# A change to a kernel

A Trainium2 kernel in Tile for eight cores. Each change is traced through the code before it is run; then its result is given, and at the end why.

## The inputs

From the reference program:

~~~python
D_MODEL = 2048
BATCH = 1
SEQ = 256
DEPTH = 1
DEC_BATCH = 1
DEC_SEQ = 256
PAST_LEN = 128
HEAD_DIM = 128
NA_HEADS = 8
GQA_Q_HEADS = 8
GQA_KV_HEADS = 2
GRID_W = 64
NA_ROWS_MAX = 8
NA_COLS = 16
NA_QCOL_BLOCK = 16
NA_KCOL_BLOCK = NA_QCOL_BLOCK + NA_COLS
Q_BLOCK = 128
ROPE_THETA = 10000.0
PLE_DIM = 256
D_FF = -(-8 * D_MODEL // (3 * 256)) * 256
RMS_EPS = 1e-6
NEG_INF = -1e30
NA_WIDTH = NA_HEADS * HEAD_DIM
GQA_Q_WIDTH = GQA_Q_HEADS * HEAD_DIM
GQA_KV_WIDTH = GQA_KV_HEADS * HEAD_DIM
IN_COLS = 3 * NA_WIDTH + GQA_Q_WIDTH + 2 * GQA_KV_WIDTH + 2 * D_MODEL
kernel_name = "hybrid_natten_gqa_sandwich_encoder"
_drawn_inputs = setup_float32
def setup_float32(seed: int = 0) -> dict:
    key = jax.random.key(0)
    ks = jax.random.split(key, 24)
    f32 = jnp.float32
    def w(k, shape, fan_in):
        return jax.random.normal(k, shape, f32) * fan_in ** -0.5
    def gain(k, shape):
        return 1.0 + 0.1 * jax.random.normal(k, shape, f32)
    return {
        "x_prompt": jax.random.normal(ks[0], (BATCH, SEQ, D_MODEL), f32),
        "x_sample": jax.random.normal(ks[1], (DEC_BATCH, DEC_SEQ, D_MODEL), f32),
        "p_prompt": jax.random.normal(ks[2], (DEPTH, BATCH, SEQ, PLE_DIM), f32),
        "p_sample": jax.random.normal(ks[3], (DEPTH, DEC_BATCH, DEC_SEQ, PLE_DIM), f32),
        "g_pre_mix": gain(ks[4], (DEPTH, D_MODEL)),
        "w_in": w(ks[5], (DEPTH, D_MODEL, IN_COLS), D_MODEL),
        "rpb": 0.1 * jax.random.normal(ks[6], (DEPTH, NA_HEADS, 2 * NA_ROWS_MAX - 1, 2 * NA_COLS - 1), f32),
        "g_q": gain(ks[7], (DEPTH, HEAD_DIM)),
        "g_k": gain(ks[8], (DEPTH, HEAD_DIM)),
        "w_branch_a": w(ks[9], (DEPTH, NA_WIDTH, D_MODEL), NA_WIDTH),
        "w_branch_b": w(ks[10], (DEPTH, GQA_Q_WIDTH, D_MODEL), GQA_Q_WIDTH),
        "w_out": w(ks[11], (DEPTH, D_MODEL, D_MODEL), D_MODEL),
        "g_post_mix": gain(ks[12], (DEPTH, D_MODEL)),
        "g_pre_ffn": gain(ks[13], (DEPTH, D_MODEL)),
        "w_ffn_in": w(ks[14], (DEPTH, D_MODEL, 2 * D_FF), D_MODEL),
        "w_ffn_out": w(ks[15], (DEPTH, D_FF, D_MODEL), D_FF),
        "g_post_ffn": gain(ks[16], (DEPTH, D_MODEL)),
        "w_ple": w(ks[17], (DEPTH, PLE_DIM, D_MODEL), PLE_DIM),
        "w_ple_gate": w(ks[18], (DEPTH, D_MODEL, D_MODEL), D_MODEL),
        "g_ple": gain(ks[19], (DEPTH, D_MODEL)),
    }
def setup_float32(seed=0):
    import zlib
    import numpy as np
    out = dict(_drawn_inputs(seed))
    spreads = {}
    factors = {}
    for name, (base, spread) in spreads.items():
        noise = np.random.default_rng([zlib.crc32(name.encode()), seed]).standard_normal(out[name].shape)
        drawn = base * np.exp(spread * noise) if base else spread * noise
        out[name] = __import__('jax').numpy.asarray(drawn.astype(out[name].dtype))
    for name, factor in factors.items():
        out[name] = (out[name] * factor).astype(out[name].dtype)
    return out
def setup_inputs():
    return {k: jnp.asarray(v).astype(jnp.bfloat16) for k, v in setup_float32(0).items()}
~~~

## The kernel

This version passes the check below. Parts that the changes do not touch are left out, as marked.

~~~python
import math
from contextlib import ExitStack, contextmanager
import ml_dtypes
import numpy as np
from concourse import mybir
import concourse.bass as bass
A = mybir.AluOpType
F = mybir.ActivationFunctionType
AX = mybir.AxisListType
BF = mybir.dt.bfloat16
F32 = mybir.dt.float32
G = [list(range(8))]
D = 2048
EPS = 1e-6
SCALE = 1.0 / math.sqrt(128.0)
def input_shard_spec():
    c = ("core_a", "core_b", "hbm")
    spec = {n: (None, None, c) for n in ("w_branch_a", "w_branch_b", "w_out", "w_ffn_out", "w_ple", "w_ple_gate")}
    for n in ("g_post_mix", "g_post_ffn", "g_ple"):
        spec[n] = (None, c)
    return spec
def rope_tables():
    t = np.arange(256)
    inv = 10000.0 ** (-np.arange(0, 64, 2, dtype=np.float32) / 64.0)
    cos, sin = [], []
    for pos in (t // 64, t % 64):
        ang = pos.astype(np.float32)[:, None] * inv[None, :]
        cos += [np.cos(ang), np.cos(ang)]
        sin += [-np.sin(ang), np.sin(ang)]
    return np.concatenate(cos + sin, axis=1).astype(np.float32)
def na_mask():
    qc = (np.arange(128) % 64)[:, None]
    kc = np.arange(64)[None, :]
    cs = np.clip(qc - 8, 0, 48)
    return np.where((kc >= cs) & (kc < cs + 16), 0.0, -1e30).astype(np.float32)
def kernel(tc, ins, outs):
    nc = tc.nc
    pid = nc.partition_id()
    V, S, P, T = nc.vector, nc.scalar, nc.gpsimd, nc.tensor
    SYNC = mybir.DependencyInfo(mybir.DependencyClass.Sync, mybir.DependencyReason.DATA)
# ... lines 41 to 50 left out
    with (
        tc.sbuf_pool(name="wp", bufs=1) as wp,
        tc.sbuf_pool(name="cp", bufs=1) as cp,
        tc.tile_pool(name="dr", bufs=1, space=bass.MemoryType.DRAM) as dr,
# ... lines 55 to 58 left out
    ):
        es = ExitStack()
        tp = ep = es.enter_context(tc.sbuf_pool(name="ep", bufs=2))
        def last_send():
            return next(i for i in reversed(nc.cur_bb.bb.instructions)
                        if i.engine == mybir.EngineType.Pool and "Broadcast" in type(i).__name__)
        def hold(stream):
            tc.hold_ready_signals(G, last_send(), stream=stream)
        def mm():
            return pmm.tile([128, 2, 256], F32, name="mm")
        chain = []
        def wload(out, in_, depth=4, after=None):
            i = nc.sync.dma_start(out=out, in_=in_)
            if len(chain) >= depth:
                tc.add_manual_dep(i.ins, chain[-depth].ins.name, SYNC, reason="throttle")
            if after is not None:
                tc.add_manual_dep(i.ins, after.ins.name, SYNC, reason="throttle")
            chain.append(i)
        es2 = ExitStack()
        es2.enter_context(tc.manual_schedule(engines={mybir.EngineType.PE, mybir.EngineType.DVE, mybir.EngineType.Activation}))
        idb = cp.tile([128, 128], BF, name="idb")
        S.dma_start(out=idb[:], in_=c_idb[:, :])
        grow = cp.tile([32, 128], BF, name="grow")
        S.dma_start(out=grow[0:16, :], in_=ins["g_pre_mix"][0].rearrange("(k p) -> k p", p=128))
        S.dma_start(out=grow[16:32, :], in_=ins["g_pre_ffn"][0].rearrange("(k p) -> k p", p=128))
        idf = cp.tile([128, 128], F32, name="idf")
        P.dma_start(out=idf[:], in_=c_idf[:, :])
        grow2 = cp.tile([4, 128], BF, name="grow2")
        P.dma_start(out=grow2[0:2, :], in_=ins["g_post_mix"][0].rearrange("(k p) -> k p", p=128))
        P.dma_start(out=grow2[2:4, :], in_=ins["g_post_ffn"][0].rearrange("(k p) -> k p", p=128))
        z = ep.tile([7, 128], BF, name="z", bufs=1)
        V.memset(z[:], 0.0)
        def bc_load(name, src, n):
            t = cp.tile([128, n], BF, name=name)
            a = src[0:1, :]
            P.dma_start(out=t[:], in_=bass.AP(a.tensor, a.offset, [[0, 128], [1, n]]))
            return t
        xin = (ins["x_prompt"][0], ins["x_sample"][0])
        xtok = []
        for s in range(2):
            xt_ = wp.tile([128, 2, D], BF, name=f"xtok{s}", tag="ag", bufs=3)
            xtok.append(xt_)
        def xload(s, t):
            wload(xtok[s][:, t, :], xin[s][t * 128:(t + 1) * 128, :])
        wi = ins["w_in"][0]
        def wsl(c0, n):
            return wi[:, bass.ds(c0, n)].rearrange("(k p) n -> p k n", p=128)
        wqkv = wp.tile([128, 16, 768], BF, name="wqkv", tag="wq_fa")
        c1 = wp.tile([128, 16384], BF, name="c1", tag="c1")
# ... lines 108 to 124 left out
        wpl = wp.tile([128, 2, 256], BF, name="wpl")
        gple = cp.tile([128, 256], BF, name="gple")
# ... lines 127 to 129 left out
        r1 = wp.tile([128, 32, 256], BF, name="r1", tag="r1")
# ... lines 131 to 135 left out
        wf = wp.tile([128, 16, 1408], BF, name="wf")
        wfi = ins["w_ffn_in"][0]
        def wf_load(dst, c0, n, k, nk, depth=3, after=None):
            wload(wf[:, k:k + nk, dst:dst + n],
                  wfi[k * 128:(k + nk) * 128, bass.ds(pid * 704 + c0, n)].rearrange("(k p) n -> p k n", p=128), depth, after)
# ... lines 141 to 146 left out
        def wf_load2(k0, k1, after=None):
            for k in range(k0, k1, 2):
                wf_load(256, 256, 256, k, 2, 2, after)
                wf_load(1024, 5632 + 256, 256, k, 2, 2, after)
        wf_load2(0, 4)
        c2 = wp.tile([128, 16384], BF, name="c2", tag="c1")
# ... lines 153 to 155 left out
        wfo = wp.tile([128, 44, 256], BF, name="wfo", tag="r1")
        def wfo_load(after):
            wfov = ins["w_ffn_out"][0].rearrange("(r f) n -> r f n", f=704)
            for j in range(5):
                for h in range(2):
                    wload(wfo[:, j * 8 + 4 * h:j * 8 + 4 * h + 4, :],
                          wfov[4 * h:4 * h + 4, j * 128:(j + 1) * 128, :].rearrange("r p n -> p r n"), 2, after)
            wrest = wfov[:, 640:704, :].rearrange("(m two) p n -> two p m n", two=2)
            for h in range(2):
                wload(wfo[64 * h:64 * h + 64, 40:44, :], wrest[h], 2, after)
            for k in range(0, 16, 4):
                wload(wpg[:, k:k + 4, :], wpgr[:, k:k + 4, :], 2)
        P.dma_start(out=z[:, 48:79], in_=ins["rpb"][0].rearrange("h a b -> (h a) b")[bass.ds(pid * 15 + 4, 7), :])
        ropek = ep.tile([128, 1, 256], F32, name="ropek", bufs=1)
        P.dma_start(out=ropek[:, 0, :], in_=c_rope[bass.ds((pid % 2) * 128, 128), :])
        sel = cp.tile([128, 2], F32, name="sel")
# ... lines 172 to 174 left out
        cb = ep.tile([128, 576], F32, name="cb", bufs=1)
# ... lines 176 to 178 left out
        rep = dr.tile([7, 64, 128], BF, name="rep")
        P.dma_start(out=rep[:], in_=z[:].rearrange("p (o f) -> p o f", o=1).to_broadcast([7, 64, 128]))
        ones = cp.tile([128, 1], BF, name="ones")
        V.memset(ones[:], 1.0)
        mh = cp.tile([128, 2], F32, name="mh")
        P.memset(mh[:], -0.5)
        gT = cp.tile([128, 36], F32, name="gT")
        gpm = cp.tile([128, 2], F32, name="gpm")
        warm = ep.tile([128, 256], BF, name="warm", tag="gtmp")
        V.memset(warm[:], 1.0)
        pw = pst.tile([128, 256], F32, name="st")
        for _ in range(18):
            T.matmul(pw[:], warm[:, 0:128], warm[:], start=True, stop=True)
        pg = ptr.tile([128, 1024], BF, name="tr")
        T.transpose(pg[:, 0:32], grow[:], idb[0:32, 0:32])
        V.tensor_copy(gT[:, 0:32], pg[:, 0:32])
        def post_gains():
            pg = ptr.tile([128, 1024], BF, name="tr")
            T.transpose(pg[:, 0:4], grow2[:], idb[0:4, 0:4])
            V.tensor_copy(gT[:, 32:36], pg[:, 0:4])
            V.tensor_scalar(out=gpm[:], in0=gT[:, 32:34], scalar1=0.5, scalar2=None, op0=A.mult)
        def rstd(dst, ss, n, scale):
            m = tp.tile([128, 2], F32, name="rs_m")
            V.tensor_scalar(out=m[:, 0:n], in0=ss, scalar1=scale, scalar2=EPS, op0=A.mult, op1=A.add)
            return P.tensor_tensor(out=dst, in0=m[:, 0:n], in1=mh[:, 0:n], op=A.pow)
        def bcast(r, name, dt=F32):
            ps = pst.tile([128, 256], F32, name="st")
            for t in range(2):
                T.matmul(ps[:, t * 128:(t + 1) * 128], r[:, t:t + 1].to_broadcast([128, 128]), idf[:], start=True, stop=True)
            o = tp.tile([128, 256], dt, name=name)
            V.tensor_copy(o[:], ps[:])
            return o
        xT = wp.tile([128, 16, 512], BF, name="xT")
        rs0 = cp.tile([128, 4], F32, name="rs0")
        rb0 = [None, None]
        ss4 = [tp.tile([128, 2, 2], F32, name="ss4") for _ in range(2)]
        def x_sq(s, t, hs=(0, 1)):
            for h in hs:
                junk = tp.tile([128, D // 2], BF, name="junk", bufs=1)
                S.activation(out=junk[:], in_=xtok[s][:, t, h * 1024:(h + 1) * 1024], func=F.Square,
                             accum_out=ss4[s][:, h, t:t + 1])
        xps = {}
        def x_tr(s, t):
            xps[s, t] = []
            for h in range(2):
                ps = (ptr, patt)[t].tile([128, 8, 128], BF, name=("tr", "att")[t])
                for k in range(8):
                    kk = h * 8 + k
                    T.transpose(ps[:, k, :], xtok[s][:, t, kk * 128:(kk + 1) * 128], idb[:])
                c = slice((2 * s + t) * 128, (2 * s + t + 1) * 128)
                V.tensor_tensor(out=xgT[:, h * 8:h * 8 + 8, c], in0=ps[:],
                                in1=gT[:, h * 8:h * 8 + 8].rearrange("p (k o) -> p k o", o=1).to_broadcast([128, 8, 128]),
                                op=A.mult)
                xps[s, t].append(ps)
        def x_cp(s, t):
            c = slice((2 * s + t) * 128, (2 * s + t + 1) * 128)
            for h in range(2):
                S.copy(xT[:, h * 8:h * 8 + 8, c], xps[s, t][h][:])
        def x_rs(s):
            ss = tp.tile([128, 2], F32, name="ssx")
            V.tensor_tensor(out=ss[:], in0=ss4[s][:, 0, :], in1=ss4[s][:, 1, :], op=A.add)
            return rstd(rs0[:, 2 * s:2 * s + 2], ss[:], 2, 1.0 / D)
        def rbc(s):
            o = ep.tile([128, 256], F32, name=f"rb0_{s}", bufs=1)
            ps = pst.tile([128, 256], F32, name="st")
            for t in range(2):
                T.matmul(ps[:, t * 128:(t + 1) * 128], rs0[:, 2 * s + t:2 * s + t + 1].to_broadcast([128, 128]), idf[:],
                         start=True, stop=True)
            V.tensor_copy(o[:], ps[:])
            rb0[s] = o
        tg = cp.tile([128, 2, 2, 512], BF, name="tg")
        def b2(ap):
            return ap.rearrange("p (o f) -> p o f", o=1).to_broadcast([128, 2, 256])
        def gate_mm(ps, gi, s, c):
            for k in range(16):
                T.matmul(ps[:, c, :], wg[:, k, gi * 256 + c * 128:gi * 256 + (c + 1) * 128],
                         xgT[:, k, s * 256:(s + 1) * 256], start=(k == 0), stop=(k == 15))
        def gate_t(ps, s, t, h):
            for k in range(8 * h, 8 * h + 8):
                for c in range(2):
                    T.matmul(ps[:, c, t * 128:(t + 1) * 128], wg[:, k, c * 128:(c + 1) * 128],
                             xgT[:, k, (2 * s + t) * 128:(2 * s + t + 1) * 128],
                             start=(k == 0 and c == 0 and t == 0), stop=(k == 15), skip_group_check=True)
        def gate_fin(ps, gi, s):
            t_ = tp.tile([128, 2, 256], BF, name="gtmp")
            V.tensor_tensor(out=t_[:], in0=ps[:], in1=b2(rb0[s][:]), op=A.mult)
            S.activation(out=tg[:, gi, :, s * 256:(s + 1) * 256], in_=t_[:], func=F.Tanh, scale=0.5)
        xsel = ep.tile([128, 16, 128], BF, name="xsel", tag="x4k", bufs=1)
        rsel = ep.tile([128, 2], F32, name="rsel", bufs=1)
        ga0, ga1 = mm(), mm()
        x_sq(0, 0)
        x_tr(0, 0)
# ... lines 271 to 295 left out
        def rope_tab(tab, g, n):
            C, Sn = tab[:, :, 0:128], tab[:, :, 128:256]
            gb = g[:].rearrange("p (o f) -> p o f", o=1).to_broadcast([128, n, 128])
            P.tensor_tensor(out=C, in0=C, in1=gb, op=A.mult)
            for t in range(n):
                sv = Sn[:, t, :].rearrange("p (a b c) -> p a b c", a=2, b=2)
                gv = g[:].rearrange("p (a b c) -> p a b c", a=2, b=2)
                for b in range(2):
                    P.tensor_tensor(out=sv[:, :, b, :], in0=sv[:, :, b, :], in1=gv[:, :, 1 - b, :], op=A.mult)
            return C, Sn
        def norm_rope(src, n, r, C, Sn, out):
            ss = tp.tile([128, 2], F32, name="ssq")
            jk = tp.tile([128, 128], BF, name="jk")
            for t in range(n):
                S.activation(out=jk[:], in_=src[:, t, :], func=F.Square, scale=r[:, t:t + 1], accum_out=ss[:, t:t + 1])
            t1 = tp.tile([128, 2, 128], F32, name="rt1", bufs=1)
            t2 = tp.tile([128, 2, 128], F32, name="rt2", bufs=1)
            V.tensor_tensor(out=t1[:, 0:n], in0=src, in1=C, op=A.mult)
            fac = tp.tile([128, 2], F32, name="fac")
# ... lines 315 to 322 left out
            def fin():
                V.tensor_tensor(out=fac[:, 0:n], in0=fac[:, 0:n], in1=r, op=A.mult)
                for t in range(n):
                    V.tensor_scalar(out=out[:, t, :], in0=t1[:, t, :], scalar1=fac[:, t:t + 1], scalar2=None, op0=A.mult)
# ... lines 327 to 329 left out
        with tc.issue_after(pow_b.ins):
            bt = ep.tile([128, 2, 256], BF, name="bt", bufs=1)
            for h in range(2):
                for t in range(2):
                    src = bass.AP(rep.tensor, rep[:].offset + (3 - 2 * t - h) * 8192 + 63, [[127, 64], [8192, 4], [1, 64]])
                    P.dma_start(out=bt[64 * h:64 * h + 64, t, :].rearrange("p (a b) -> p a b", a=4), in_=src)
        pkv = mm()
        for k in range(16):
            T.matmul(pkv[:, 0, :], xsel[:, k, :], wqkv[:, k, 512:768], start=(k == 0), stop=(k == 15))
        rbc(1)
        gate_fin(ga1, 0, 1)
        kvp = ep.tile([128, 2, 128], BF, name="kvp", bufs=1)
        kn = ep.tile([128, 2, 128], BF, name="kn", tag="at")
        vt = ep.tile([128, 2, 128], BF, name="vt", tag="at")
        rv = ep.tile([128, 1], F32, name="rv", bufs=1)
# ... lines 345 to 351 left out
        with tc.issue_after(pow_k.ins):
            ptok = ep.tile([128, 4, 256], BF, name="ptok", tag="junk", bufs=1)
            for s, n in enumerate(("p_prompt", "p_sample")):
                P.dma_start(out=ptok[:, 2 * s:2 * s + 2, :], in_=ins[n][0, 0].rearrange("(t p) f -> p t f", p=128))
        qk = ep.tile([128, 2, 2, 256], BF, name="qk", bufs=1)
        def qk_mm(ps, s, i, k0, k1):
            for k in range(k0, k1):
                T.matmul(ps[:, i, :], wqkv[:, k, i * 128:(i + 1) * 128], xgT[:, k, s * 256:(s + 1) * 256],
                         start=(k == 0), stop=(k == 15))
        def qk_fin(ps, s):
            V.tensor_tensor(out=qk[:, s, :, :], in0=ps[:], in1=b2(rb0[s][:]), op=A.mult)
        qps = mm()
        qk_mm(qps, 0, 0, 0, 16)
        kfin()
        qk_mm(qps, 0, 1, 0, 16)
        qk_fin(qps, 0)
        qps = mm()
        qk_mm(qps, 1, 0, 0, 16)
        pk = ptr.tile([128, 1024], BF, name="tr")
# ... lines 371 to 374 left out
        kvall = ep.tile([128, 8, 2, 128], BF, name="kvall", tag="x4k", bufs=1)
# ... lines 376 to 378 left out
        kvs = ep.tile([128, 4, 2, 128], BF, name="kvs", bufs=1)
        va = ep.tile([128, 4, 128], BF, name="va", bufs=1)
        qn = ep.tile([128, 4, 128], BF, name="qn", bufs=1)
        qbT = ep.tile([128, 2, 256], BF, name="qbT", bufs=1)
        def vq(s):
            ps = mm()
            for t in range(2):
                tt = 2 * s + t
                for k in range(16):
                    T.matmul(ps[:, t, :], xgT[:, k, tt * 128:(tt + 1) * 128], wqkv[:, k, 256:512],
                             start=(k == 0), stop=(k == 15))
            return ps
        def vq_fin(ps, s):
            for t in range(2):
                S.mul(va[:, 2 * s + t, :], ps[:, t, 0:128], rs0[:, 2 * s + t:2 * s + t + 1])
            norm_rope(ps[:, :, 128:256], 2, rs0[:, 2 * s:2 * s + 2], Cq, Sq, qn[:, 2 * s:2 * s + 2, :])[1]()
        def qtr(s):
            pq = ptr.tile([128, 1024], BF, name="tr")
            for t in range(2):
                T.transpose(pq[:, t * 128:(t + 1) * 128], qn[:, 2 * s + t, :], idb[:])
            V.tensor_copy(qbT[:, s, :], pq[:, 0:256])
        biasm = ep.tile([128, 2, 256], F32, name="biasm", bufs=1)
        def scores(s, kind):
            ps = patt.tile([128, 2, 256], F32, name="att")
# ... lines 403 to 408 left out
            mx = tp.tile([128, 2], F32, name="mx")
            nm = tp.tile([128, 2], F32, name="nm")
            if kind == 0:
                sc = tp.tile([128, 2, 256], F32, name="f512")
# ... lines 413 to 418 left out
            pe = tp.tile([128, 2, 256], BF, name="pe")
            sm = tp.tile([128, 2], F32, name="sm")
# ... lines 421 to 424 left out
        def norm_p(st):
            pe, sm = st
            V.reciprocal(sm[:], sm[:])
            for t in range(2):
                V.tensor_scalar(out=pe[:, t, :], in0=pe[:, t, :], scalar1=sm[:, t:t + 1], scalar2=None, op0=A.mult)
        def p_tr(st):
            pe = st[0]
            pt = ptr.tile([128, 1024], BF, name="tr")
            for kt in range(2):
                for t in range(2):
                    T.transpose(pt[:, kt * 256 + t * 128:kt * 256 + (t + 1) * 128], pe[:, t, kt * 128:(kt + 1) * 128], idb[:])
            pT = tp.tile([128, 2, 256], BF, name="pT")
            V.tensor_copy(pT[:].rearrange("p a b -> p (a b)"), pt[:, 0:512])
            return pT
        STR = ("A", "B")
        def agtile(name):
            return wp.tile([128, 8, 2, 256], BF, name=name, tag="ag", bufs=3)
        atall = [agtile("atall0"), agtile("atall1")]
        def pv(s, kind, pT):
            po = patt.tile([128, 2, 256], F32, name="att")
            for kt in range(2):
                v = va[:, 2 * s + kt, :] if kind == 0 else kvs[:, 2 * s + kt, 1, :]
                T.matmul(po[:, 0, :], v, pT[:, kt, :], start=(kt == 0), stop=(kt == 1))
            at = tp.tile([128, 256], BF, name="at", tag="at")
            S.copy(at[:], po[:, 0, :])
            full = atall[s]
            with tc.collective(replica_groups=G, shared_outs=[full[:, :, kind, :]], sems=1, stream=f"at{s}{kind}") as cc:
                inc = cc.remote_dma_broadcast_einops(full[:, :, kind, :], at[:], remote_sem=cc.sems[0],
                                                     repeat="R p f -> S p R f")
                cc.wait_inc(cc.sems[0], inc, acquire=[full[:, :, kind, :]])
        eT = cp.tile([128, 4, 256], BF, name="eT")
        def e_mm(s):
            pp = ptr.tile([128, 2, 512], BF, name="tr")
            for t in range(2):
                for k in range(2):
                    T.transpose(pp[:, k, t * 128:(t + 1) * 128], ptok[:, 2 * s + t, k * 128:(k + 1) * 128], idb[:])
            pT2 = tp.tile([128, 2, 256], BF, name="pT")
            V.tensor_copy(pT2[:], pp[:, :, 0:256])
            return pT2
        def e_fin(s, pT2):
            ps = mm()
            for t in range(2):
                for k in range(2):
                    T.matmul(ps[:, t, :], pT2[:, k, t * 128:(t + 1) * 128], wpl[:, k, :], start=(k == 0), stop=(k == 1))
            S.copy(eT[:, 2 * s:2 * s + 2, :], ps[:])
        def branch_mm(ps, s, br):
            for c in range(2):
                for r in range(8):
                    T.matmul(ps[:, c, :], wba[:, br * 8 + r, c * 128:(c + 1) * 128], atall[s][:, r, br, :],
                             start=(r == 0), stop=(r == 7))
# ... lines 475 to 487 left out
        vq_fin(vps, 1)
        gb = mm()
        gate_mm(gb, 1, 0, 0)
        pv(0, 0, pT)
# ... lines 492 to 500 left out
        gate_fin(gb, 1, 0)
        gb = mm()
        gate_mm(gb, 1, 1, 0)
        gq1 = scores(1, 1)
        pT = p_tr(gq0)
        norm_p(gq1)
        pe0 = e_mm(0)
        psA = mm()
        branch_mm(psA, 0, 0)
        pv(0, 1, pT)
# ... lines 511 to 517 left out
        pre = ep.tile([128, 1], BF, name="pre", bufs=1)
# ... lines 519 to 521 left out
        pre2 = lp.tile([128, 1], BF, name="pre2", bufs=1)
        eg = lp.tile([128, 4, 256], BF, name="eg", bufs=1)
        hloc = lp.tile([128, 2, 512], F32, name="hloc", bufs=1)
        mmc = [0]
        def mm5():
            mmc[0] += 1
            if mmc[0] % 5 in (2, 4):
                return patt.tile([128, 2, 256], F32, name="att")
            return mm()
        def hook(hooks, key):
            if key in hooks:
                hooks[key]()
        mall = []
        for s in range(2):
# ... lines 536 to 543 left out
            u = tp.tile([128, 2, 256], F32, name="f512")
            V.scalar_tensor_tensor(out=u[:], in0=tg[:, 0, :, ts], scalar=1.0, in1=ps[:], op0=A.add, op1=A.mult)
            m2 = tp.tile([128, 2, 256], BF, name="m2")
            with tc.collective(replica_groups=G, shared_outs=[full[:]], sems=2, stream=f"m{s}") as cc:
                for c in range(2):
# ... lines 549 to 552 left out
                    u2 = tp.tile([128, 256], F32, name="u2", tag="gs", bufs=2)
# ... lines 554 to 560 left out
        def bk(ap, n):
            return ap.rearrange("p (o f) -> p o f", o=1).to_broadcast([128, n, 256])
        def send(cc, i, dst, src):
            inc = cc.remote_dma_broadcast_einops(dst, src, remote_sem=cc.sems[i], repeat="R p f -> S p R f")
            cc.wait_inc(cc.sems[i], inc, acquire=[dst])
        class Stat:
            def __init__(self, s, name, scale=1.0 / D):
                self.s, self.name, self.scale = s, name, scale
            def mm(self, sq, cc=None, sem=0):
                ps = pst.tile([128, 256], F32, name="st")
                for t in range(2):
                    for c in range(2):
                        T.matmul(ps[:, t:t + 1], sq[:, c, t * 128:(t + 1) * 128], ones[:], start=(c == 0), stop=(c == 1))
                o = tp.tile([128, 2], F32, name="stl")
                self.cp = V.tensor_copy(o[:], ps[:, 0:2])
                if cc is None:
                    self.send(o)
                else:
                    send(cc, sem, self.rec[:], o[:])
            def alloc(self):
                self.rec = tp.tile([128, 8, 2], F32, name="strec", bufs=4)
            def send(self, o):
                self.alloc()
                with tc.collective(replica_groups=G, shared_outs=[self.rec[:]], sems=1, stream="s" + STR[self.s]) as cc:
                    send(cc, 0, self.rec[:], o[:])
            def red(self):
                sm = tp.tile([128, 2], F32, name="stsum")
                V.reduce_sum(sm[:], self.rec[:].rearrange("p r t -> p t r"), axis=AX.X)
                self.r = tp.tile([128, 2], F32, name="str")
                self.pow = rstd(self.r[:], sm[:], 2, self.scale)
            def bc(self):
                ps = ptr.tile([128, 512], F32, name="tr")[:, 0:256]
                for t in range(2):
                    T.matmul(ps[:, t * 128:(t + 1) * 128], self.r[:, t:t + 1].to_broadcast([128, 128]), idf[:],
                             start=True, stop=True)
                return ps
        class Sandwich:
            def __init__(self, s, gcol, sqs, name):
                self.s, self.gcol, self.sqs, self.name = s, gcol, sqs, name
                self.pay = tp.tile([128, 2, 256], BF, name="pay")
                self.sq = tp.tile([128, 2, 256], BF, name="sq")
                self.full = agtile(f"{name}all{s}")
                self.st = Stat(s, name)
            def sqc(self, ps, c):
                self.mmps = ps
                S.activation(out=self.sq[:, c, :], in_=ps[:, 0, :], func=F.Square, scale=self.sqs)
            def pay_c(self, c):
                if self.name == "mix" and self.s and c:
                    S.mul(self.pay[:, c, :], self.mmps[:, 0, :], self.gcol[:, c:c + 1])
                else:
                    V.tensor_scalar(out=self.pay[:, c, :], in0=self.mmps[:, 0, :], scalar1=self.gcol[:, c:c + 1], scalar2=None,
                                    op0=A.mult)
                send(self.cc, c, self.full[:, :, c, :], self.pay[:, c, :])
            def c0(self, ps):
                self.sqc(ps, 0)
                self.st.alloc()
                self.cm = tc.collective(replica_groups=G, shared_outs=[self.full[:], self.st.rec[:]], sems=3, stream=f"x{self.s}")
                self.cc = self.cm.__enter__()
                self.pay_c(0)
                if self.name == "mix" and self.s == 0:
                    hold("x1")
            def c1(self, ps):
                self.sqc(ps, 1)
            def stat_mm(self):
                self.st.mm(self.sq, self.cc, 2)
                self.pay_c(1)
                self.cm.__exit__(None, None, None)
                if self.name == "mix":
                    for n in (("sA", "f0", "g0"), ("sB", "f1", "g1"))[self.s]:
                        hold(n)
                if self.name == "y" and self.s == 1:
                    hold("z")
            def red(self):
                self.st.red()
            def bc(self):
                self.ps = self.st.bc()
                self.rbb = tp.tile([128, 256], BF, name="rbb")
                V.tensor_copy(self.rbb[:], self.ps)
            def views(self, c, r0, n, t=None):
                t0, nt = (0, 256) if t is None else (t * 128, 128)
                ts = slice(self.s * 256 + t0, self.s * 256 + t0 + nt)
                return (self.full[:, r0:r0 + n, c, t0:t0 + nt],
                        xT[:, :, ts].rearrange("p (r c) f -> p r c f", c=2)[:, r0:r0 + n, c, :])
            def cmul(self, c, r0, n, t=None):
                fv, xv = self.views(c, r0, n, t)
                rb = self.rbb[:] if t is None else self.rbb[:, t * 128:(t + 1) * 128]
                V.tensor_tensor(out=fv, in0=fv, in1=rb.rearrange("p (o f) -> p o f", o=1).to_broadcast([128, n, rb.shape[-1]]),
                                op=A.mult)
            def cadd(self, c, r0, n, t=None):
                fv, xv = self.views(c, r0, n, t)
                V.tensor_tensor(out=xv, in0=xv, in1=fv, op=A.add)
            def chunk(self, c, r0, n, par=1):
                self.cmul(c, r0, n)
                self.cadd(c, r0, n)
                self.cg(c, r0, n, par)
            def cg(self, c, r0, n, par=1):
                fv, xv = self.views(c, r0, n)
                if self.name == "mix":
                    for i in range(n):
                        k = 2 * (r0 + i) + c
                        if i % 2 == par:
                            V.tensor_scalar(out=fv[:, i, :], in0=xv[:, i, :], scalar1=gT[:, 16 + k:17 + k], scalar2=None,
                                            op0=A.mult)
                        else:
                            S.mul(fv[:, i, :], xv[:, i, :], gT[:, 16 + k:17 + k])
            def local(self):
                ts = slice(self.s * 256, (self.s + 1) * 256)
                yg = tp.tile([128, 2, 256], F32, name="yg")
                V.tensor_tensor(out=yg[:], in0=self.pay[:], in1=bk(self.ps, 2), op=A.mult)
                self.last = V.tensor_tensor(out=hloc[:, :, ts], in0=hloc[:, :, ts], in1=yg[:], op=A.add)
        KSEQ = list(range(0, 16, 2)) + list(range(1, 16, 2))
        def sq_h(s):
            sq = tp.tile([128, 2, 256], BF, name="sq")
            S.activation(out=sq[:], in_=hloc[:, :, s * 256:(s + 1) * 256], func=F.Square)
            return sq
        def wout(s, sw, hooks):
            for c in range(2):
                ps = mm5()
                for i, k in enumerate(KSEQ):
                    hook(hooks, (c, i))
                    T.matmul(ps[:, 0, :], wo[:, k, c * 128:(c + 1) * 128], mall[s][:, k // 2, k % 2, :],
                             start=(i == 0), stop=(i == 15))
                (sw.c0, sw.c1)[c](ps)
        sa = Sandwich(0, gpm, 0.5, "mix")
        wout(0, sa, {})
        sb = Sandwich(1, gpm, 0.5, "mix")
        wout(1, sb, {(0, 5): lambda: (sa.stat_mm(), wf_load2(4, 16, sa.st.cp), sa.red()),
                         (1, 8): lambda: sa.bc()})
        sa.cmul(0, 0, 1)
        sa.cmul(0, 1, 1)
        sa.cadd(0, 0, 1)
        sa.cadd(0, 1, 1)
        sa.cg(0, 0, 1, 0)
        sa.cg(0, 1, 1)
        sa.cmul(0, 2, 2)
        sb.stat_mm()
        sa.cadd(0, 2, 2)
        sa.cmul(0, 4, 4)
        sa.cg(0, 2, 2)
        sa.cadd(0, 4, 4)
        sa.cmul(1, 0, 4)
        sa.cg(0, 4, 4)
        sa.cadd(1, 0, 4)
        sb.red()
        sa.cmul(1, 4, 4)
        sa.cg(1, 0, 4)
        sa.cadd(1, 4, 4)
        sa.cg(1, 4, 4)
        sa.local()
        for k in range(0, 16, 8):
            wf_load(512, 512, 192, k, 8, 3)
        for k in range(0, 16, 8):
            wf_load(1280, 5632 + 512, 128, k, 8, 3)
            wf_load(704, 5632 + 640, 64, k, 8, 3)
        wfo_load(sa.last)
        sqa = sq_h(0)
        r2 = [Stat(0, "r2"), Stat(1, "r2")]
        r2b = [None, None]
        def r2_bc(s):
            ps = r2[s].bc()
            r2b[s] = tp.tile([128, 256], F32, name="r2b")
            V.tensor_copy(r2b[s][:], ps)
        fall = []
        def ffn_in(s, sw, hooks):
            def rhs(k):
                return sw.full[:, k // 2, k % 2, :]
            fa = fB if s else wp.tile([128, 44, 256], BF, name="fall0", tag="wq_fa")[:]
            fr = tp.tile([64, 8, 256], BF, name="fr", bufs=1)
            fall.append(fa)
            fl = tp.tile([128, 5, 256], BF, name="fl", bufs=1)
            fs = tp.tile([64, 256], BF, name="fs", bufs=1)
            def lhs(gu, j, k):
                return wf[:, k, gu * 768 + j * 128:gu * 768 + (j + 1) * 128]
            def evac(cc, j, psg, psu, dst, n):
                gs = tp.tile([128, 256], BF, name="gs")
                V.tensor_tensor(out=gs[0:n], in0=psg, in1=r2b[s][0:n], op=A.mult)
                sl = tp.tile([128, 256], BF, name="sl")
                S.activation(out=sl[0:n], in_=gs[0:n], func=F.Silu)
                us = tp.tile([128, 256], BF, name="us")
                V.tensor_tensor(out=us[0:n], in0=psu, in1=r2b[s][0:n], op=A.mult)
                V.tensor_tensor(out=dst, in0=sl[0:n], in1=us[0:n], op=A.mult)
                if j < 5:
                    send(cc, j % 2 if j < 2 else j - 2, fa[:, j * 8:(j + 1) * 8, :], fl[:, j, :])
                else:
                    send(cc, 3, fr[:], fs[:])
            def evj(cc, j):
                evac(cc, j, pss[j][:, 0, :], pss[j][:, 1, :], fl[:, j, :], 128)
            def jmm(j, gu):
                if gu == 0:
                    pss.append(mm5())
                for k in range(16):
                    T.matmul(pss[j][:, gu, :], lhs(gu, j, k), rhs(k), start=(k == 0), stop=(k == 15))
            pss = [mm5(), mm5()]
            for i, k in enumerate(KSEQ):
                hook(hooks, ("k", i))
                for j in range(2):
                    for gu in range(2):
                        T.matmul(pss[j][:, gu, :], lhs(gu, j, k), rhs(k), start=(i == 0 and gu == 0), stop=(i == 15),
                                 skip_group_check=True)
            hook(hooks, "pair")
            jmm(2, 0)
            jmm(2, 1)
            hook(hooks, "2b")
            with tc.collective(replica_groups=G, shared_outs=[fa[:, 0:16, :]], sems=2, stream=f"f{s}") as cc:
                evj(cc, 0)
                hook(hooks, "e0")
                evj(cc, 1)
            hook(hooks, "e1")
            jmm(3, 0)
            hook(hooks, "3a")
            jmm(3, 1)
            hook(hooks, "3b")
            with tc.collective(replica_groups=G, shared_outs=[fa[:, 16:40, :], fr[:]], sems=4, stream=f"g{s}") as cc:
                evj(cc, 2)
                jmm(4, 0)
                evj(cc, 3)
                hook(hooks, "4a")
                jmm(4, 1)
                hook(hooks, "4b")
                ps = mm5()
                for k in range(16):
                    T.matmul(ps[:, 0, :], wf[:, k, 640:768], rhs(k), start=(k == 0), stop=(k == 15))
                evj(cc, 4)
                evac(cc, 5, ps[0:64, 0, :], ps[64:128, 0, :], fs[:], 64)
            hook(hooks, "end")
            frv = fr[:].rearrange("p (m two) f -> p two m f", two=2)
            def rest():
                for h in range(2):
                    V.tensor_copy(fa[64 * h:64 * h + 64, 40:44, :], frv[:, h, :, :])
            return rest
        sqb = []
        hooks = {("k", 12): lambda: sb.bc(),
                 ("k", 14): lambda: (r2[0].mm(sqa), sb.chunk(0, 0, 4)),
                 "pair": lambda: (r2[0].red(), sb.chunk(0, 4, 4), sb.chunk(1, 0, 4)),
                 "2b": lambda: r2_bc(0),
                 "e0": lambda: (sb.local(), sqb.append(sq_h(1))),
                 "3b": lambda: r2[1].mm(sqb[0]),
                 "4a": lambda: sb.chunk(1, 4, 4),
                 "4b": lambda: r2[1].red()}
        rest0 = ffn_in(0, sa, hooks)
        P.tensor_tensor(out=eg[:], in0=eT[:], in1=bk(gple[:], 4), op=A.mult)
        rest1 = ffn_in(1, sb, {("k", 8): lambda: r2_bc(1), "e1": rest0})
        S.activation(out=pre2[:], in_=ones[:], func=F.Sigmoid)
        def ffn_out(s, sw, hooks):
            for c in range(2):
                ps = mm5()
                for kt in range(44):
                    hook(hooks, (c, kt))
                    T.matmul(ps[:, 0, :], wfo[:, kt, c * 128:(c + 1) * 128], fall[s][:, kt, :], start=(kt == 0), stop=(kt == 43))
                (sw.c0, sw.c1)[c](ps)
        ya = Sandwich(0, gT[:, 34:36], 1.0, "y")
        ffn_out(0, ya, {(0, 38): rest1})
        def h_y():
            ya.bc()
            ya.chunk(0, 0, 4)
            ya.chunk(0, 4, 4)
        def h_y1():
            ya.chunk(1, 0, 4)
            ya.chunk(1, 4, 4)
        yb = Sandwich(1, gT[:, 34:36], 1.0, "y")
        ffn_out(1, yb, {(0, 5): lambda: (ya.stat_mm(), ya.red()), (0, 28): h_y, (1, 2): h_y1})
        yb.stat_mm()
        yb.red()
        class Ple:
            def __init__(self, s, ps):
                self.s = s
                self.ps = ps
            def mm(self, i0, n, ts=(0, 1)):
                s = self.s
                for i in range(i0, i0 + n):
                    k = KSEQ[i]
                    for t in ts:
                        T.matmul(self.ps[t][:, 0, :], xT[:, k, s * 256 + t * 128:s * 256 + (t + 1) * 128], wpg[:, k, :],
                                 start=(i == 0), stop=(i == 15))
            def alloc(self):
                s = self.s
                self.th = tp.tile([128, 2, 256], BF, name="th", tag="pay")
                self.z = tp.tile([128, 2, 256], BF, name="z", tag="sq")
                self.zg = tp.tile([128, 2, 256], BF, name="zg", tag="m2")
                self.o = tp.tile([128, 2], F32, name="stl")
                self.rec = tp.tile([128, 2, 8], F32, name="strec", bufs=4)
                self.sm = tp.tile([128, 2], F32, name="stsum")
                self.r = tp.tile([128, 2], F32, name="str")
                self.dg = tp.tile([128, 2, 128], BF, name="dg")
                self.full = agtile(f"oall{s}")
                fl = self.full[:].rearrange("p r c f -> p (r c f)")
                self.fo = fl.rearrange("p (t q f) -> p t q f", t=2, q=4)
                self.foR = fl.rearrange("p (t r f) -> p t r f", t=2, r=8)
            def sig(self, t):
                S.activation(out=self.th[:, t, :], in_=self.ps[t][:, 0, :], func=F.Sigmoid)
            def zmul(self, t, e=None):
                (e or V).tensor_tensor(out=self.z[:, t], in0=self.th[:, t], in1=eT[:, 2 * self.s + t], op=A.mult)
            def zgmul(self, e, t):
                e.tensor_tensor(out=self.zg[:, t], in0=self.th[:, t], in1=eg[:, 2 * self.s + t, :], op=A.mult)
            def ssq(self, t, e):
                jk = tp.tile([128, 256], BF, name="jk2", tag="sl")
                if e is S:
                    S.activation(out=jk[:], in_=self.z[:, t, :], func=F.Square, accum_out=self.o[:, t:t + 1])
                else:
                    V.scalar_tensor_tensor(out=jk[:], in0=self.z[:, t, :], scalar=1.0, in1=self.z[:, t, :], op0=A.mult,
                                           op1=A.mult, accum_out=self.o[:, t:t + 1])
            def send_stat(self, t):
                sem = cc.sems[4 * self.s + 2 * t]
                inc = cc.remote_dma_broadcast_einops(self.rec[:, t, :], self.o[:, t:t + 1], remote_sem=sem,
                                                     repeat="R p f -> S p (R f)")
                cc.wait_inc(sem, inc, acquire=[self.rec[:, t, :]])
            def send_z(self, t):
                src = self.zg if self.s else self.th
                send(cc, 4 * self.s + 2 * t + 1, self.foR[:, t], src[:, t, :])
            def red(self, t, e):
                sm = self.sm[:, t:t + 1]
                if e is S:
                    jk = tp.tile([128, 8], F32, name="stjk")
                    S.activation(out=jk[:], in_=self.rec[:, t, :], func=F.Copy, scale=1.0 / D, bias=EPS / 8, accum_out=sm)
                else:
                    m = tp.tile([128, 2], F32, name="rs_m")
                    V.reduce_sum(m[:, 0:1], self.rec[:, t, :], axis=AX.X)
                    V.tensor_scalar(out=sm, in0=m[:, 0:1], scalar1=1.0 / D, scalar2=EPS, op0=A.mult, op1=A.add)
                P.tensor_tensor(out=self.r[:, t:t + 1], in0=sm, in1=mh[:, 0:1], op=A.pow)
            def own(self):
                s = self.s
                xo = tp.tile([128, 2, 256], BF, name="xo", tag="yg")
                P.tensor_copy(xo[:], xT[:, bass.ds(pid * 2, 2), s * 256:(s + 1) * 256])
                ps = ptr.tile([128, 2, 256], F32, name="tr")
                for t in range(2):
                    for c in range(2):
                        T.matmul(ps[:, t, c * 128:(c + 1) * 128], xo[:, c, t * 128:(t + 1) * 128], idb[:],
                                 start=(t == 0 and c == 0), stop=False, skip_group_check=True)
                self.ht = ps
            def of(self, t):
                T.matmul(self.ht[:, t, :], self.dg[:, t, :], self.zg[:, t, :], start=False, stop=True, skip_group_check=True)
                S.copy(self.th[:, t, :], self.ht[:, t, :])
            def store_g(self, t):
                nc.sync.dma_start(out=outs[self.s][0, t * 128:(t + 1) * 128, :].rearrange("p (q f) -> p q f", q=4), in_=self.fo[:, t])
            def diag1(self, e, t):
                if e is S:
                    S.mul(self.dg[:, t, :], idb[:], self.r[:, t:t + 1])
                else:
                    V.tensor_scalar(out=self.dg[:, t, :], in0=idb[:], scalar1=self.r[:, t:t + 1], scalar2=None, op0=A.mult)
            def htr(self, t, q):
                s = self.s
                kind = next(banks)
                if kind == "a":
                    ps = patt.tile([128, 512], F32, name="att")
                elif kind == "t":
                    ps = ptr.tile([128, 512], F32, name="tr")
                else:
                    ps = pmm.tile([128, 512], F32, name="mm")
                for k in range(4):
                    T.matmul(ps[:, k * 128:(k + 1) * 128], xT[:, q * 4 + k, s * 256 + t * 128:s * 256 + (t + 1) * 128], idb[:],
                             start=(k == 0), stop=False, skip_group_check=True)
                return ps
            def fin(self, t, q, ps, e):
                T.matmul(ps[:], self.dg[:, t, :], self.fo[:, t, q, :], start=False, stop=True, skip_group_check=True)
                dst = fout[:, t, q * 512:(q + 1) * 512]
                if e is S:
                    S.copy(dst, ps[:])
                else:
                    V.tensor_copy(dst, ps[:])
            def store(self, t, c0=0, n=2048):
                nc.sync.dma_start(out=outs[self.s][0, t * 128:(t + 1) * 128, c0:c0 + n], in_=fout[:, t, c0:c0 + n])
        banks = iter("attm" "mmta")
        fout = c2[:, 0:4096].rearrange("p (t f) -> p t f", t=2)
        @contextmanager
        def pq():
            last = next(i for i in reversed(nc.cur_bb.bb.instructions) if i.engine == mybir.EngineType.Pool)
            with tc.issue_after(last):
                yield
        pa = Ple(0, [mm(), mm()])
        pb = Ple(1, [mm(), patt.tile([128, 2, 256], F32, name="att")])
        pa.alloc()
        pb.alloc()
        un = ((0, 0, 4), (0, 4, 4), (1, 0, 4), (1, 4, 4))
        def pbm(u, t):
            c, r0, n = un[u]
            pb.mm(8 * c + r0, n, (t,))
        with tc.collective(replica_groups=G, shared_outs=[pa.full[:], pa.rec[:], pb.full[:], pb.rec[:]], sems=8, stream="z") as cc:
            pa.mm(0, 16, (0,))
            pa.own()
            pa.sig(0)
            pa.zmul(0)
            pa.ssq(0, S)
            with tc.issue_after(yb.st.pow.ins):
                pa.zgmul(P, 0)
            with pq():
                pa.send_stat(0)
            pa.mm(0, 2, (1,))
            yb.bc()
            pa.mm(2, 14, (1,))
            yb.cmul(*un[0], 0)
            yb.cmul(*un[1], 0)
            yb.cadd(*un[0], 0)
            pbm(0, 0)
            with pq():
                pa.red(0, S)
            pa.sig(1)
            pa.diag1(S, 0)
            yb.cadd(*un[1], 0)
            pbm(1, 0)
            pa.zmul(1)
            yb.cmul(*un[2], 0)
            with pq():
                pa.zgmul(P, 1)
            pa.ssq(1, S)
            pa.of(0)
            yb.cmul(*un[3], 0)
            yb.cadd(*un[2], 0)
            pbm(2, 0)
            with pq():
                pa.send_stat(1)
            with pq():
                pa.send_z(0)
            yb.cadd(*un[3], 0)
            pbm(3, 0)
            yb.cmul(*un[0], 1)
            yb.cmul(*un[1], 1)
            yb.cadd(*un[0], 1)
            pbm(0, 1)
            with pq():
                pa.red(1, S)
            pa.diag1(S, 1)
            pb.sig(0)
            yb.cmul(*un[2], 1)
            yb.cadd(*un[1], 1)
            pbm(1, 1)
            pb.zmul(0)
            pb.ssq(0, S)
            with pq():
                pb.zgmul(P, 0)
            yb.cmul(*un[3], 1)
            yb.cadd(*un[2], 1)
            pbm(2, 1)
            pa.of(1)
            with pq():
                pa.send_z(1)
            with pq():
                pb.send_stat(0)
            with pq():
                pb.send_z(0)
            yb.cadd(*un[3], 1)
            pbm(3, 1)
            pb.sig(1)
            with pq():
                pb.red(0, S)
            pb.zmul(1)
            pb.ssq(1, V)
            pb.zgmul(V, 1)
            with pq():
                pb.send_stat(1)
            with pq():
                pb.send_z(1)
            pb.diag1(S, 0)
        pa.store_g(0)
        pa.store_g(1)
        tl = [pb.htr(0, q) for q in range(4)]
        for q in range(4):
            pb.fin(0, q, tl[q], (V, S)[q % 2])
        pb.store(0)
        with pq():
            pb.red(1, V)
        pb.diag1(V, 1)
        tl = [pb.htr(1, q) for q in range(4)]
        for q in range(4):
            pb.fin(1, q, tl[q], (V, S)[q % 2])
            if q % 2:
                pb.store(1, (q - 1) * 512, 1024)
        es2.close()
        es.close()
~~~

## The check

Each version is built for the chip and then run in the instruction-level simulator with its race detector on. The run must end, and the outputs must be finite and agree with the reference within bounds. A version can fail by a data race, a semaphore race, a deadlock, NaN or inf, wrong values, a read of memory that it has not written, or a refusal by the build. The simulator fills memory that was never written with NaN and refuses most reads of bytes that still belong to an earlier tile. Tile gives a tile its slot at its first write; tiles of one tag take their slots in the order in which the code first writes them, while other ready work may be reordered; a deadlock over slots is found when the kernel is built.

## Change 1, to the kernel above

~~~diff
--- before.py
+++ after.py
@@ -819,8 +819,6 @@
             ya.chunk(1, 4, 4)
         yb = Sandwich(1, gT[:, 34:36], 1.0, "y")
         ffn_out(1, yb, {(0, 5): lambda: (ya.stat_mm(), ya.red()), (0, 28): h_y, (1, 2): h_y1})
-        yb.stat_mm()
-        yb.red()
         class Ple:
             def __init__(self, s, ps):
                 self.s = s
@@ -928,6 +926,9 @@
                 yield
         pa = Ple(0, [mm(), mm()])
         pb = Ple(1, [mm(), patt.tile([128, 2, 256], F32, name="att")])
+        pa.mm(0, 5, (0,))
+        yb.stat_mm()
+        yb.red()
         pa.alloc()
         pb.alloc()
         un = ((0, 0, 4), (0, 4, 4), (1, 0, 4), (1, 4, 4))
@@ -935,7 +936,7 @@
             c, r0, n = un[u]
             pb.mm(8 * c + r0, n, (t,))
         with tc.collective(replica_groups=G, shared_outs=[pa.full[:], pa.rec[:], pb.full[:], pb.rec[:]], sems=8, stream="z") as cc:
-            pa.mm(0, 16, (0,))
+            pa.mm(5, 11, (0,))
             pa.own()
             pa.sig(0)
             pa.zmul(0)
@@ -976,6 +977,7 @@
             yb.cmul(*un[1], 1)
             yb.cadd(*un[0], 1)
             pbm(0, 1)
+            pa.of(1)
             with pq():
                 pa.red(1, S)
             pa.diag1(S, 1)
@@ -990,7 +992,6 @@
             yb.cmul(*un[3], 1)
             yb.cadd(*un[2], 1)
             pbm(2, 1)
-            pa.of(1)
             with pq():
                 pa.send_z(1)
             with pq():
~~~

### Trace

1. The diff, hunk by hunk.
   - Hunk 1 removes `yb.stat_mm()` and `yb.red()` after `ffn_out(1, ...)`.
   - Hunk 2 puts `pa.mm(0, 5, (0,))`, `yb.stat_mm()` and `yb.red()` after `pa` and `pb` are built and before `pa.alloc()`. It touches `pa.ps[0]` (tag `mm`), `xT`, `wpg`, the tag `st` bank, `yb.st.rec`, and sems 1 and 2 of stream `x1`.
   - Hunk 3 turns `pa.mm(0, 16, (0,))` into `pa.mm(5, 11, (0,))`.
   - Hunk 4 adds `pa.of(1)` after `pbm(0, 1)`, before `pa.red(1, S)` and `pa.diag1(S, 1)`. It touches `pa.ht[:, 1, :]`, `pa.dg[:, 1, :]`, `pa.zg[:, 1, :]` and `pa.th[:, 1, :]`.
   - Hunk 5 removes the old `pa.of(1)` after `pbm(2, 1)`.

2. Is the split accumulation still one group? The first call runs i = 0 to 4, with k = 0, 2, 4, 6, 8; `start=(i == 0)` fires once. The second runs i = 5 to 15, with k = 10, 12, 14, 1, ..., 15; `stop=(i == 15)` fires once. Sixteen terms in all, each k once. Between the parts PE runs only the `stat_mm` matmuls, into a `pst` tile. The Trainium skill's PSUM page says that `first_mm` clears its own bank and quadrants only, and two live tiles do not share a bank. The sum survives.

3. Are the operands of the early part ready? k = 0 to 8 even are columns with c = 0 of stream 0, written by `ya.chunk(0, 0, 4)` and `ya.chunk(0, 4, 4)` in `h_y`, traced inside `ffn_out(1, ...)`. `pa.mm` uses `self.ps` and `self.s`, both set in `__init__`, so running before `pa.alloc()` is harmless.

4. Can the `mm` slots deadlock, since `yb.pay_c(1)` now reads its PSUM tile after `pa.ps[0]` is first written? Counting `mm5`: the loop over `s` before `wout` takes 1 to 5, `wout` takes 6 to 9, the two `ffn_in` calls 10 to 21, `ya` 22 and 23, `yb` 24 and 25. Number 24 leaves 4 modulo 5 and is an `att` tile; 23 and 25 are `mm` tiles. The pool's buffer count is left out, but `pa` holds two `mm` tiles at once during the z section, so there are at least two slots. With two, `pa.ps[0]` takes the slot of number 23, whose last reader was `ya.stat_mm`, traced at kt = 5 of the preceding loop. No cycle; more slots only loosen this.

5. Does the move disturb the collectives or names? `yb.stat_mm` still closes `yb.cm` and calls `hold("z")` before the `stream="z"` section opens. `yb.st.pow` is set by `yb.red()` before `tc.issue_after(yb.st.pow.ins)` needs it. The first writes of `yb.pay` still precede those of `pa.th`, which shares tag `pay`. These hunks close.

6. Hunk 4: who writes `dg[:, 1, :]` before `of(1)`? The call runs `T.matmul(self.ht[:, t, :], self.dg[:, t, :], self.zg[:, t, :], ...)` with t = 1. `zg[:, 1]` comes from `pa.zgmul(P, 1)`, traced earlier. For `dg`, the only writer is `diag1`, into `self.dg[:, t, :]`. `pa.diag1(S, 0)` has filled columns 0 to 127, 256 bytes per partition. `pa.diag1(S, 1)` fills the other 256 bytes, but now comes after `of(1)`.

7. Could the tracker still make the matmul wait for `diag1(S, 1)`? Dependencies follow traced accesses: the read is traced first, so the later write waits for the read, a write-after-read edge. PE, DVE and Activation are also under `manual_schedule`. Nothing delays the matmul until the diagonal exists; nothing hangs either.

8. Could an older tile have left a harmless value there? Tag `dg` occurs only in `Ple.alloc`, once for each stream, and `pa.dg` is its first tile. Whether the pool sits over freed space is in lines left out; in either case those bytes are unwritten or another tile's. A value from an unwritten half would go into `ht[:, 1, :]`, be copied to `th[:, 1]` and be sent by `send_z(1)`.

9. Hunk 5 has no separate hazard: `send_z(1)` still follows the copy in `of(1)`.

10. The split and the moved statistics hold. The fault is certain on every schedule: `of(1)` reads half of `pa.dg` before its sole writer. NaN in the output would be its consequence. The forecast is a read of memory not yet written.

Verdict before the run: it reads memory that it has not written, or goes out of bounds (chance of passing: 2 in 100).

### Result

The version read memory that it had not written, or went out of bounds.

~~~text
concourse.bass_interp.WorkerFailure: Worker process crashed during simulation: 1 (exit code 1), 2 (exit code 1), 3 (exit code 1), 4 (exit code 1), 5 (exit code 1), 6 (exit code 1), 7 (exit code 1), 8 (exit code 1)
Worker 1 raised RuntimeError: Attempt to read data for sbuf tensor dg_2173 (id: 233) accessed memory that's potentially conflicting with
- pT_977 (line 436, id: 114)
(The other workers' errors are in this exception's `raised`, and on stderr.)
~~~

## Trying a fix

Step 6 found it. `dg_2173` (id 233) is `pa.dg`, read by `pa.of(1)` before `pa.diag1(S, 1)` writes its second half; `pT_977` (id 114) is the earlier tile still owning those bytes. The repair puts `pa.of(1)` directly after that write, still ahead of `pbm(1, 1)`.

~~~diff
--- before.py
+++ after.py
@@ -978,8 +978,8 @@
             yb.cadd(*un[0], 1)
             pbm(0, 1)
-            pa.of(1)
             with pq():
                 pa.red(1, S)
             pa.diag1(S, 1)
+            pa.of(1)
             pb.sig(0)
             yb.cmul(*un[2], 1)
~~~

The matmul now reads a diagonal half whose writer is traced before it, so it waits for that write. `pa.send_stat(1)` and the power in `pa.red(1, S)` precede it and need nothing from `pa.of(1)`, so no cycle forms across engines or cores. The copy into `th[:, 1, :]` still follows `pa.zmul(1)` and `pa.zgmul(P, 1)`. The remaining risk is a fault in the moved statistics that the first one hid; the slot count in step 4 speaks against it. Chance of passing: 90 in 100.

The patched version passed the check.

The run confirms that ordering `pa.of(1)` behind `pa.diag1(S, 1)` removes the refusal; it tests the split `pa.mm` and the moved statistics only together, and the patched version was not run on a chip. The patch cures the fault. It gives up the place of `pa.of(1)` ahead of `pa.red(1, S)`. Another place is just before the block that calls `pa.send_z(1)`, as before the change.

## Why change 1 failed

The deciding rule is that a read is ordered only after writes traced before it; it comes from Tile's dependency tracking, and the refusal comes from the message. Before the change, `pa.of(1)` stood after `pbm(2, 1)`, behind the diagonal's write. A chip would be harmed: the matmul would use old bytes as the diagonal, and `send_z(1)` would broadcast the result. Not run.

The trace in hindsight. The forecast was right, and steps 6 to 8 decided it. One reason in step 4 is false: the z section does not need `pa` to hold two `mm` tiles at once, since `pa.sig(0)`, the last reader of `pa.ps[0]`, is traced before `pa.mm(0, 2, (1,))` first writes `pa.ps[1]`. The count of at least two `mm` slots still holds: in `ffn_in(0, ...)` numbers 10 and 11 are both `mm` tiles, and the loop over `KSEQ` accumulates into both in turn. The message settles step 8's doubt: the bytes conflicted with another tile's. So the NaN that step 10 names does not follow: old bytes of another tile may be finite and give wrong values instead. The patched version, which moves `pa.of(1)` alone, keeps the split `pa.mm` and the moved `yb.stat_mm()`, so the closings of steps 2, 3 and 5 and the "No cycle" of step 4 hold in the simulator. The trace named no second fault, and the run of the patched version showed none.

To carry over. When a read is moved earlier in the code, find for each slice of each operand its last writer and check that it still stands before the read; an earlier write to the tile's other half does not cover it.
